# A change to a kernel

A Trainium2 kernel in Tile. Each change is traced through the code before it is run; then its result is given, and at the end why.

## The inputs

From the reference program:

~~~python
D_MODEL = 1024
BATCH = 1
SEQ = 1024
DEPTH = 1
GRID_W = 64
CTX_LEN = 256
N_HEADS = 8
QK_NOPE_DIM = 64
QK_ROPE_DIM = 32
V_HEAD_DIM = 64
Q_LORA_RANK = 256
KV_LORA_RANK = 128
ATTN_WIDTH = N_HEADS * V_HEAD_DIM
MLA_IN_WIDTH = Q_LORA_RANK + KV_LORA_RANK + QK_ROPE_DIM
ROPE_BASE = 10000.0
SOFTMAX_SCALE = (QK_NOPE_DIM + QK_ROPE_DIM) ** -0.5
Q_BLOCK = 128
SSM_WIDTH = D_MODEL - ATTN_WIDTH
SSM_GROUP = 16
N_SSM_GROUPS = SSM_WIDTH // SSM_GROUP
SSM_STATE = 64
DT_MIN = 0.001
DT_MAX = 0.1
IN_PROJ_WIDTH = MLA_IN_WIDTH + SSM_WIDTH
MIX_WIDTH = ATTN_WIDTH + SSM_WIDTH
N_EXPERT_GROUPS = 4
EXPERTS_PER_GROUP = 8
N_EXPERTS = N_EXPERT_GROUPS * EXPERTS_PER_GROUP
EXPERT_TOP_K = 2
D_FF_EXPERT = 256
ALPHA = (2 * DEPTH) ** 0.25
BETA = (8 * DEPTH) ** -0.25
EPS = 1e-6
kernel_name = "hymba_mla_s5_hmoe_deepnorm_dit"
_first_inputs = setup_inputs
_narrow_inputs = setup_inputs
~~~

The reference program's inputs, by name, type and shape:

~~~text
x: float32 [1, 1024, 1024]
c: float32 [1, 1024]
ctx: float32 [1, 256, 1024]
c_ctx: float32 [1024]
w_ada: float32 [1, 1024, 6144]
b_ada: float32 [1, 6144]
w_in: float32 [1, 1024, 928]
q_norm_g: float32 [1, 256]
kv_norm_g: float32 [1, 128]
w_uq: float32 [1, 256, 768]
w_ukv: float32 [1, 128, 1024]
ssm_a_re: float32 [1, 2, 32, 64]
ssm_a_im: float32 [1, 2, 32, 64]
ssm_log_dt: float32 [1, 2, 32]
ssm_b_re: float32 [1, 2, 32, 64, 16]
ssm_b_im: float32 [1, 2, 32, 64, 16]
ssm_c_re: float32 [1, 2, 32, 16, 64]
ssm_c_im: float32 [1, 2, 32, 16, 64]
ssm_d: float32 [1, 512]
w_glu: float32 [1, 512, 512]
b_glu: float32 [1, 512]
gn_attn_g: float32 [1, 512]
gn_ssm_g: float32 [1, 512]
w_o: float32 [1, 1024, 1024]
ln1_g: float32 [1, 1024]
ln1_b: float32 [1, 1024]
w_router_group: float32 [1, 1024, 4]
b_router_group: float32 [1, 4]
w_router_expert: float32 [1, 1024, 32]
b_router_expert: float32 [1, 32]
w_exp_gate: float32 [1, 32, 1024, 256]
w_exp_up: float32 [1, 32, 1024, 256]
w_exp_down: float32 [1, 32, 256, 1024]
ln2_g: float32 [1, 1024]
ln2_b: float32 [1, 1024]
~~~

## The kernel

This version passes the check below. Parts that the changes do not touch are left out, as marked.

~~~python
import math
from contextlib import ExitStack
import numpy as np
import concourse.bass as bass
import concourse.tile as tile
from concourse import mybir
F32 = mybir.dt.float32
F32R = mybir.dt.float32r
BF = mybir.dt.bfloat16
I32 = mybir.dt.int32
AF = mybir.ActivationFunctionType
OP = mybir.AluOpType
AX = mybir.AxisListType
D = 1024
NT = 1024
NC = 256
H = 8
NOPE, ROPE, VD = 64, 32, 64
G, P, HG = 32, 64, 16
T = 8
NE = 32
FF = 256
ALPHA = 2.0 ** 0.25
EPS = 1e-6
# ... lines 25 to 32 stand in the diff
class Mem:
    def __init__(self, base, n):
        self.base, self.n = base, n
        self.tensors = {}
        self.free_ = [[0, n, 0]]
        self.live = {}
        self.t = 0
        self.names = {}
    def _fit(self, n):
        c = [b for b in self.free_ if b[1] >= n]
# ... lines 43 to 46 left out
    def alloc(self, n, name="", end=False):
        n = (n + 31) // 32 * 32
        best = None if end else self._fit(n)
        if best is None:
# ... lines 51 to 63 left out
            if end:
                s = fit[-1][0] + fit[-1][1] - n
                keep = []
                for b in self.free_:
                    lo, hi = max(b[0], s), min(b[0] + b[1], s + n)
# ... lines 69 to 90 left out
    def tensor(self, nc, s, n, dt):
        k = (self.base + 4 * s, n, dt)
        if k not in self.tensors:
            self.tensors[k] = nc.alloc_sbuf_tensor_at(f"m{k[0]}_{n}_{'r' if dt is F32R else 'f'}", [128, n], dt,
                                                      offset=k[0])
        return self.tensors[k][:]
    def zone(self, n, name="", end=False):
        s = self.alloc(n, name, end)
        z = Mem(self.base + 4 * s, n)
        z.tensors, z.s = self.tensors, s
        return z
# ... lines 102 to 107 stand in the diff
class Buf:
    def __init__(self, nc, mem, shape, name="", end=False):
        self.nc, self.mem, self.shape = nc, mem, shape
        self.n = int(np.prod(shape))
        self.s = mem.alloc(self.n, name, end)
    def _view(self, dt):
        v = self.mem.tensor(self.nc, self.s, self.n, dt)
        if len(self.shape) > 1:
            names = "abcdef"[:len(self.shape)]
            v = v.rearrange(f"p ({' '.join(names)}) -> p {' '.join(names)}",
                            **{c: k for c, k in zip(names[1:], self.shape[1:])})
        return v
    @property
    def f(self):
        return self._view(F32)
# ... lines 123 to 128 left out
    def free(self):
        self.mem.free(self.s)
def layout(x, c, ctx, c_ctx, w_ada, b_ada, w_in, q_norm_g, kv_norm_g, w_uq, w_ukv,
# ... lines 132 to 169 left out
    ld = np.broadcast_to(np.asarray(ssm_log_dt)[0][:, None, :], (2, P, G)).reshape(128, G)
    a["s5p"] = np.stack([dp(ssm_a_re), dp(ssm_a_im), ld], 1)
    br, bi = (np.asarray(v)[0].transpose(0, 2, 1, 3).reshape(128, G, HG) for v in (ssm_b_re, ssm_b_im))
    cr, ci = (np.asarray(v)[0].transpose(0, 3, 1, 2).reshape(128, G, HG) for v in (ssm_c_re, ssm_c_im))
    a["s5b"] = np.stack([br, bi, cr, ci], 1)
    dd = np.zeros((4, 32, 8), f)
# ... lines 176 to 190 left out
    a["wx"] = np.concatenate([gu.reshape(NE, 8, 128, 2 * FF).transpose(0, 2, 1, 3).reshape(NE, 128, 16 * FF),
                              np.asarray(w_exp_down)[0].reshape(NE, 2, 128, D).transpose(0, 2, 1, 3)
                              .reshape(NE, 128, 2 * D)], -1)
# ... lines 194 to 196 left out
    a["cst"] = np.concatenate([
        np.eye(128, dtype=f),
        (pi[:, None] < pi[None, :]).astype(f),
        np.broadcast_to(pi[None, :], (128, 128)),
        i16.reshape(128, 16),
# ... lines 202 to 208 stand in the diff
    base = (nc.sbuf_base + 127) // 128 * 128
    NW = (nc.sbuf_usable_end - base) // 512 * 128
    nc.alloc_sbuf_tensor("arena", [128, NW + (base - nc.sbuf_base + 3) // 4], F32)
    pp = ctx.enter_context(tc.tile_pool(name="pp", bufs=1, space=bass.MemoryType.PSUM))
    dr = ctx.enter_context(tc.tile_pool(name="dr", bufs=1, space=bass.MemoryType.DRAM))
    mem = Mem(base, NW)
# ... lines 215 to 220 stand in the diff
        def __call__(self):
            self.i += 1
            return self.items[self.i % len(self.items)]
    def cp(o, i, scale=1.0):
        A.activation(o, i, AF.Copy, scale=scale)
    def tt(o, x, y, op, e=None):
        (e or V).tensor_tensor(o, x, y, op=op)
    def split(lo_r, raw, hi_r, hi_f):
        cp(hi_r, raw)
        tt(lo_r, raw, hi_f, OP.subtract)
    def mm3(o, lh, ll, rh, rl, start, stop_):
        PE.matmul(o, lh, rh, start=start, stop=False)
        PE.matmul(o, lh, rl, start=False, stop=False)
        PE.matmul(o, ll, rh, start=False, stop=stop_)
    cst = buf(128 * 3 + 16 + 32 + 1, name="cst", end=True)
    SP.dma_start(cst.f, a["cst"])
    ident, tri, slot, i16, e32, pidx = (cst.f[:, 0:128], cst.f[:, 128:256], cst.f[:, 256:384],
# ... lines 238 to 245 left out
    ones = buf(128, name="ones", end=True)
    V.memset(ones.f, 1.0)
    def powmh(o, i):
        Gp.tensor_tensor(o, i, mhalf.to_broadcast(list(i.shape)), op=OP.pow)
    Ud = dr.tile([T, 512, 192], F32, name="Ud")
    Kd = dr.tile([HG, G, 240], F32, name="Kd")
    Rd = dr.tile([128, G, 2, 128], F32, name="Rd")
    Gd = dr.tile([T, 512, 128], F32, name="Gd")
# ... lines 254 to 259 stand in the diff
        nonlocal a8, rS
        s5p = buf(3, G, name="s5p", zone=z5)
        s5b = buf(4, G, HG, name="s5b", zone=z5)
        A.dma_start(s5p.f, a["s5p"])
        A.dma_start(s5b.f, a["s5b"])
        rS = Ring([5, 6])
        z = buf(16, G, name="s5z", zone=z5)
        are, aim, ldt = (s5p.f[:, i] for i in range(3))
        dt, mag, ang, kk, sn, co, rd, nr, cre, cim, t0, t1 = (z.f[:, i] for i in range(12))
        pw = buf(9, 2, G, name="pw", zone=z5)
# ... lines 270 to 274 left out
        V.tensor_scalar(kk, kk, 12582912.0, None, op0=OP.subtract)
# ... lines 276 to 279 left out
        A.activation(co, ang, AF.Sin, scale=0.5)
# ... lines 281 to 335 left out
        st = []
# ... lines 337 to 343 left out
        for gc in range(8):
# ... lines 345 to 347 left out
            pr_, pi_ = (pq.f[:, :, i, gs].rearrange("p j g -> p g j")[:, :, :, None].to_broadcast([128, 4, 8, HG])
# ... lines 349 to 369 left out
            pr_, pi_ = (pr.f[:, :, i, gs].rearrange("p j g -> p g j")[:, :, :, None].to_broadcast([128, 4, 9, HG])
# ... lines 371 to 419 left out
    def ada_half(hf):
        rows = slice(64 * hf, 64 * hf + 64)
# ... lines 422 to 433 left out
        pv = ps[:, b, 0:256].rearrange("p (q j r) -> p j q r", q=4, j=2)
# ... lines 435 to 441 left out
    def split_win(q):
        for kk in range(2):
            lo, hi = win[q, kk]
            split(lo.r, lo.f, hi.r, hi.g)
    rope = buf(NT, name="rope", end=True)
    wr = buf(8, 36, name="wr", end=True)
    brt = buf(36, name="br", end=True)
    blocks = [("cT", 0, 256, 1), ("xT", 0, 512, 0), ("xT", 512, 512, 0)]
    xb = {}
    def load_x(i, k0=0, k1=8):
        nm, o, n, st = blocks[i]
# ... lines 453 to 458 left out
    def split_x(i, ks):
        nm, o, n, st = blocks[i]
# ... lines 461 to 485 left out
    def finish(i, ft, b):
        nm, o, n, st = blocks[i]
        o_ = ps[:, b, :n]
# ... lines 489 to 553 left out
    for w_ in wa.items:
# ... lines 555 to 573 left out
    for _ in s5:
        pass
    rS = Ring(list(range(8)))
    cqn = [[(buf(512, name="cqn_lo", end=True), buf(512, name="cqn_hi", end=True)) for _ in range(2)] for _ in range(2)]
    ckn = [(buf(n, name="ckn_lo", end=True), buf(n, name="ckn_hi", end=True)) for n in (512, 512, 256)]
    kr = buf(NT + NC, name="kr", end=True)
# ... lines 580 to 608 left out
    for ft in range(8):
# ... lines 610 to 615 left out
        if ft % 2:
            for kk in range(2):
                for w_ in win.pop((ft // 2, kk)):
                    w_.free()
        if ft == 3:
            U = buf(G, 192, name="U", end=True)
            for s in range(T):
                SP.dma_start(U.f[s * HG:(s + 1) * HG], Ud[s].rearrange("(g h) n -> h g n", h=HG))
            wkv_l, wkv_h = buf(D, name="wkv_l", end=True), buf(D, name="wkv_h", end=True)
            SP.dma_start(wkv_l.f, a["wukv"])
    free_x(2)
    wuq_l, wuq_h = ([buf(D, name="wuq", end=True) for _ in range(2)] for _ in range(2))
# ... lines 628 to 633 stand in the diff
        return Wc.f[:, n] if n < 32 else Wl.f[:, n - 32]
    for gc in range(4):
        wi = wis[gc]
        for gl in range(8):
            g = 8 * gc + gl
            b = rS()
            for ri in range(2):
                o = slice(ri * 160, ri * 160 + 160)
                PE.matmul(ps[0:64, b, o], wi.f[:, gl, ri, 0:64], U.f[:, g, 0:160], start=True, stop=True)
                PE.matmul(ps[64:128, b, o], wi.f[:, gl, ri, 64:128], U.f[:, g, 32:192][:, ::-1],
                          start=True, stop=True)
            src = ps[:, b, 0:320].rearrange("p (r n) -> p r n", r=2)
            for w_, c0, n in ((Wc, 0, 32), (Wl, 32, 128)):
                dst = w_.f[:, :, :, g].rearrange("p n r -> p r n")
                if g % 2:
                    cp(dst, src[:, :, c0:c0 + n])
                else:
                    V.tensor_copy(dst, src[:, :, c0:c0 + n])
        wi.free()
    U.free()
    swp = buf(2, 2, G, name="scan", end=True)
    swv = buf(2, 2, G, name="scan")
    for n in range(1, 160):
        e, sw = (V, swv) if n < NV else (Gp, swp)
        tt(sw.f, Wn(n - 1)[:, None].to_broadcast([128, 2, 2, G]), a8.f, OP.mult, e)
        tt(Wn(n), Wn(n), sw.f[:, 0], OP.add, e)
        tt(Wn(n), Wn(n), sw.f[:, 1, ::-1], OP.add, e)
# ... lines 661 to 667 stand in the diff
    identr = buf(128, name="identr", end=True)
    cp(identr.r, ident)
    NK = (NT + NC) // 128
    v = buf(NK, 512, name="v", end=True)
    ring2 = Ring([(0, 1), (2, 3), (4, 5)])
    ring1 = Ring([6, 7])
    def ck(o, n):
        lo, hi = ckn[o // 512]
        return hi.r[:, o % 512:o % 512 + n], lo.r[:, o % 512:o % 512 + n]
    for kt in range(NK):
        b = ring1()
        mm3(ps[:, b, :], *ck(kt * 128, 128), wkv_h.r[:, 512:], wkv_l.r[:, 512:], True, True)
        cp(v.f[:, kt], ps[:, b, :])
    NB = 2
    kh = [buf(NT + NC, name="kh", end=True) for _ in range(NB)]
    kl = [buf(NT + NC, name="kl", end=True) for _ in range(NB)]
    for i in range(NB):
        cp(kh[i].r[64:96], kr.f[64:96])
        tt(kl[i].r[64:96], kr.f[64:96], kh[i].g[64:96], OP.subtract)
# ... lines 687 to 692 stand in the diff
    def prep(h):
        i = h % NB
        hs = slice(h * 64, h * 64 + 64)
        d = ring2()
        pk = ps[0:64, d[0]:d[0] + 2, :]
        for hf in range(2):
            mm3(pk[:, hf], wkv_h.r[:, hs], wkv_l.r[:, hs], *ck(hf * 512, 512), True, True)
        pkf = pk.rearrange("p a b -> p (a b)")
        cp(kh[i].r[0:64, 0:NT], pkf)
        tt(kl[i].r[0:64, 0:NT], pkf, kh[i].g[0:64, 0:NT], OP.subtract)
# ... lines 703 to 712 left out
        for hf in range(2):
            for k in range(2):
                w_ = slice(h * 128, h * 128 + 128)
                lo, hi = cqn[k][hf]
# ... lines 717 to 726 left out
        for q in range(8):
            if q % 4 == 0:
# ... lines 729 to 733 left out
                V.reduce_max(mx.f[:, 1, q:q + 4], ps[:, d[0]:d[0] + 2, :].rearrange("p a (b n) -> p (a b) n", b=2),
                             axis=AX.X)
# ... lines 736 to 764 left out
    def attend(h, filler):
# ... lines 766 to 802 left out
        for _ in filler:
            pass
        bs = ring2()[0]
        for hf in range(2):
# ... lines 807 to 821 left out
        rows = slice((h % 2) * 64, (h % 2) * 64 + 64)
        for hf in range(2):
            A.activation(attn[h // 2].f[rows, hf * 512:hf * 512 + 512], o.f[hf * 64:hf * 64 + 64], AF.Identity,
                         scale=ga_c[hf * 64:hf * 64 + 64, h:h + 1])
        for w_ in (r, o, t, x, xh):
            w_.free()
    for _ in prep(0):
# ... lines 829 to 832 left out
    for w_ in [kh[0], kl[0], wkv_l, wkv_h] + wuq_l + wuq_h + [w_ for q in ckn + cqn[0] + cqn[1] for w_ in q]:
        w_.free()
    def readout():
# ... lines 836 to 847 left out
        for gq in range(8):
# ... lines 849 to 871 left out
            if gq % 2:
                g32.append(buf(NT, name="g"))
                SP.dma_start(g32[-1].f.rearrange("p (t c) -> p t c", t=T),
                             Gd[:, gq // 2 * 128:gq // 2 * 128 + 128].rearrange("t f c -> f t c"))
            yield
        for w_ in (M, U, Wl):
            w_.free()
    g32, wgl, wgh = [], [], []
# ... lines 880 to 885 stand in the diff
        split(wgl[k].r, wgl[k].f, wgh[k].r, wgh[k].g)
    sqs = buf(NT, name="sqs")
    gl_, gh = [], []
    for k in range(4):
        A.activation(g32[k].f, g32[k].f, AF.Gelu_apprx_tanh)
        gl_.append(buf(NT, name="g_lo")), gh.append(buf(NT, name="g_hi"))
        cp(gh[k].r, g32[k].f)
        tt(gl_[k].r, g32[k].f, gh[k].g, OP.subtract)
    for ft in range(4):
        b0, b1 = rS(), rS()
        sg = buf(NT, name="sg")
        for hf, b in ((0, b0), (1, b1)):
# ... lines 898 to 901 left out
            A.activation(sg.f[:, cs_], ps[:, b, :], AF.Sigmoid, bias=bg_c[:, ft:ft + 1])
        tt(g32[ft].f, g32[ft].f, sg.f, OP.mult)
        sg.free()
        sq = sqs if ft == 0 else buf(NT, name="sq")
        A.activation(sq.f, g32[ft].f, AF.Square)
        if ft:
            tt(sqs.f, sqs.f, sq.f, OP.add, Gp)
            sq.free()
# ... lines 910 to 915 stand in the diff
        for hf in range(2):
            j = 2 * row + hf
            PE.matmul(ps[:, d[hf], :], sel.f[:, j], mod.f[:, g], start=True, stop=True)
# ... lines 919 to 925 left out
    sh_f = bcast(1, 1)
    sc_f = bcast(0, 2)
    g_f = bcast(1, 2)
    sel.free(), mod.free()
    lnv = [buf(NT, name="lnv") for _ in range(2)]
    for i in range(2):
        SP.dma_start(lnv[i].f, a["lnv"][i:i + 1, :].to_broadcast([128, NT]))
    l1g, l1b = (w_.f for w_ in lnv)
    t = buf(NT, name="t")
    tt(t.f, l1b, sc_f.f, OP.mult)
    tt(sh_f.f, sh_f.f, l1b, OP.add)
    tt(sh_f.f, sh_f.f, t.f, OP.add)
    V.scalar_tensor_tensor(sc_f.f, sc_f.f, 1.0, l1g, op0=OP.add, op1=OP.mult)
    V.tensor_scalar(l1g, l1g, ALPHA, None, op0=OP.mult)
# ... lines 940 to 945 stand in the diff
        SP.dma_start(lo.f, a["wo"][k])
        tt(lo.f, lo.f, g_a.f, OP.mult, Gp if k % 4 == 3 else V)
        split(lo.r, lo.f, hi.r, hi.g)
        wol.append(lo), woh.append(hi)
    g_a.free()
    rst = buf(2, 8, name="rst")
    b, b2 = rS(), rS()
    for i in range(8):
        r0 = 64 * (i // 4)
        PE.matmul(ps[:, b if i < 4 else b2, i:i + 1], sqa.f[r0:r0 + 64, (i % 4) * 128:(i % 4) * 128 + 128],
# ... lines 956 to 965 left out
    ah = [buf(NT, name="a_hi") for _ in range(4)]
    for j in range(4):
        split(attn[j].r, attn[j].f, ah[j].r, ah[j].g)
    xa = []
    rD = Ring([(0, 1), (2, 3), (4, 5), (6, 7)])
    for i in range(8):
        ts_ = slice(i * 128, i * 128 + 128)
        xa.append(buf(NT, name="xa"))
        SP.dma_start(xa[i].f, a["xn"][:, i])
        cp(xa[i].f, xa[i].f, scale=ALPHA)
        d = rD()
        for hf in range(2):
            ns = slice(hf * 512, hf * 512 + 512)
            for k in range(4):
                mm3(ps[:, d[hf], :], ah[k].r[:, ts_], attn[k].r[:, ts_], woh[k].r[:, ns], wol[k].r[:, ns],
# ... lines 981 to 1006 stand in the diff
        n = int(np.prod(shape))
        v = w.mem.tensor(nc, w.s, w.n, F32).bitcast(BF)[:, 0:n]
# ... lines 1009 to 1025 stand in the diff
    bS = 7
    def route(i0, i1):
        n = i1 - i0
# ... lines 1029 to 1116 stand in the diff
            w.free()
    Td = dr.tile([128, 3, NX], I32, name="Td")
# ... lines 1119 to 1139 stand in the diff
        inc, inc2, exc = tmp(NE), tmp(NE), tmp(NE)
        V.tensor_copy(inc, ext)
        for k in (1, 2, 4, 8, 16):
# ... lines 1143 to 1180 stand in the diff
            ns = slice(hf * 512, hf * 512 + 512)
# ... lines 1182 to 1236 stand in the diff
            for k in range(4):
                PE.transpose(ps[:, z, k * 128:(k + 1) * 128], it.h.f[:, (4 * z + k) * 128:(4 * z + k + 1) * 128], ident)
        for z in range(2):
            hh, hl = buf(4, 128, name="hT_h"), buf(4, 128, name="hT_l")
            cp(hh.r.rearrange(f2), ps[:, z])
            tt(hl.r.rearrange(f2), ps[:, z], hh.g.rearrange(f2), OP.subtract)
            it.hh.append(hh), it.hl.append(hl)
    def gate_up(it):
        b = rAU()
        for k in range(8):
            z, c_ = k // 4, k % 4
            w_ = slice(k % 2 * 512, k % 2 * 512 + 512)
            mm3(ps[:, b, :], it.hh[z].r[:, c_], it.hl[z].r[:, c_], it.hi[k // 2].r[:, w_], it.lo[k // 2].r[:, w_],
                k == 0, k == 7)
        it.b = b
        for w_ in it.hh + it.hl + it.lo[:4] + it.hi[:4]:
            w_.free()
    def act(it):
        s_, it.z = buf(FF, name="silu"), buf(FF, name="z")
        A.activation(s_.f, ps[:, it.b, 0:FF], AF.Silu)
        V.scalar_tensor_tensor(it.z.f, ps[:, it.b, FF:], it.gt, s_.f, op0=OP.mult, op1=OP.mult)
        s_.free()
    def z_t(it):
        for k in range(2):
            PE.transpose(ps[:, 6, k * 128:(k + 1) * 128], it.z.f[:, k * 128:(k + 1) * 128], ident)
        it.z.free()
        it.zh, it.zl = buf(2, 128, name="zh"), buf(2, 128, name="zl")
# ... lines 1264 to 1270 stand in the diff
            b = rY()
            for k in range(2):
                mm3(ps[:, b, :], it.zh.r[:, k], it.zl.r[:, k], it.hi[4 + k].r[:, ns], it.lo[4 + k].r[:, ns],
                    k == 0, k == 1)
            it.by.append(b)
# ... lines 1276 to 1326 stand in the diff
    nreg = nc.values_load(nx.f[0:1].bitcast(I32), min_val=0, max_val=NX - 1)
    xi = buf(4, name="xi")
# ... lines 1329 to 1336 stand in the diff
        act(it)
        z_t(it)
        down(it)
        store(it)
    xi.free()
    for w_ in hg.items:
        w_.free()
    ys = []
    for i in range(8):
        y = buf(NT, name="y0"), buf(NT, name="y1")
        for k in range(2):
            SP.dma_start(y[k].f, Yd[k * NT + i * 128:k * NT + i * 128 + 128])
        ys.append(y)
    for i in range(8):
        y0, y1 = ys[i]
# ... lines 1352 to 1365 stand in the diff
_INS = ["x", "c", "ctx", "c_ctx", "w_ada", "b_ada", "w_in", "q_norm_g", "kv_norm_g", "w_uq", "w_ukv",
        "ssm_a_re", "ssm_a_im", "ssm_log_dt", "ssm_b_re", "ssm_b_im", "ssm_c_re", "ssm_c_im", "ssm_d",
        "w_glu", "b_glu", "gn_attn_g", "gn_ssm_g", "w_o", "ln1_g", "ln1_b",
        "w_router_group", "b_router_group", "w_router_expert", "b_router_expert",
        "w_exp_gate", "w_exp_up", "w_exp_down", "ln2_g", "ln2_b"]
def kernel(**inputs):
    import concourse.bacc as bacc
    from concourse.bass_utils import run_bass_kernel_spmd
# ... lines 1374 to 1381 left out
~~~

## The check

Each version is built for the chip and then run in the instruction-level simulator with its race detector on. The run must end, and the outputs must be finite and agree with the reference within bounds. A version can fail by a data race, a semaphore race, a deadlock, NaN or inf, wrong values, a read of memory that it has not written, or a refusal by the build. The simulator fills memory that was never written with NaN and refuses most reads of bytes that still belong to an earlier tile. Tile gives a tile its slot at its first write; tiles of one tag take their slots in the order in which the code first writes them, while other ready work may be reordered; a deadlock over slots is found when the kernel is built. The race detector takes semaphore waits and drains, with what follows from them, as order. Queue order serves between TensorE's matmuls and transposes, except in the row-tile case below; on another engine it does not order a compute instruction's write after an earlier compute instruction's read, whatever the distance. It also counts as data races, when nothing orders them, two engines on one PSUM bank and 32-partition quadrant, reads included; two matmuls from different row tiles of one tiling mode into one bank and quadrant; and two Pool instructions in which different Q7 cores both read or both write the same 16 partitions, the cores being counted from each operand's start partition. A wait on an engine's compute instruction covers its earlier compute instructions. Most reads of SBUF or PSUM bytes last written under another tensor's name are refused, padding included.

## Change 1, to the kernel above

~~~diff
--- before.py
+++ after.py
@@ -25,8 +25,10 @@
 SCALE = (NOPE + ROPE) ** -0.5
 GRID_W = 64
 AGE = 6
-NZR = 3584
-RG = ((0, 6), (6, 8))
+NZR = 4096
+RES1, RESA, RESB, RESC = 8, 10, 10, 1
+NPA, NRS = 4, 6
+RG = ((0, 4), (4, 8))
 NZ5 = 24 * 1024
 NQ = 4
 NV = 33
@@ -102,6 +104,13 @@
     def drop(self, z):
         assert not z.live, z.names
         self.free(z.s)
+    def room(self, n):
+        c, e, k = 0, -1, 0
+        for b in sorted(self.free_):
+            k = k + b[1] if b[0] == e else b[1]
+            c += k // n - (k - b[1]) // n if b[0] == e else k // n
+            e = b[0] + b[1]
+        return c
     def free(self, s):
         self.t += 1
         self.free_.append([s, self.live.pop(s), self.t])
@@ -202,7 +211,7 @@
         np.broadcast_to(np.arange(32, dtype=f)[None], (128, 32)),
         pi[:, None]], 1)
     return {k: np.ascontiguousarray(v, dtype=f) for k, v in a.items()}
-def body(ctx, tc, a, out):
+def body(ctx, tc, a, out, dump=None, stop=99):
     nc = tc.nc
     V, A, Gp, PE, SP = nc.vector, nc.scalar, nc.gpsimd, nc.tensor, nc.sync
     ctx.enter_context(tc.manual_schedule(engines={mybir.EngineType.SP}))
@@ -215,6 +224,9 @@
     ps = pp.tile([128, 8, 512], F32, name="ps")
     def buf(*shape, name="", end=False, zone=None):
         return Buf(nc, zone or mem, shape, name, end)
+    if dump is None:
+        def dump(*_):
+            pass
     class Ring:
         def __init__(self, items):
             self.items, self.i = items, -1
@@ -254,6 +266,14 @@
     Wid = dr.tile([128, G, 2, 128], F32, name="Wid")
     Hd = dr.tile([NT, D], F32, name="Hd")
     Yd = dr.tile([2 * NT, D], F32, name="Yd")
+    class later_on:
+        def __init__(self, n):
+            self.n = n
+        def __enter__(self):
+            self.p = tc.cur_priority
+            tc.cur_priority = self.p + self.n
+        def __exit__(self, *_):
+            tc.cur_priority = self.p
     a8 = rS = None
     z5 = mem.zone(NZ5, "z5")
     def s5_setup():
@@ -628,6 +648,9 @@
     for k in range(2):
         SP.dma_start(wuq_l[k].f, a["wuq"][k])
     ccl.free(), sig.free(), shx.free(), scx.free()
+    dump("kr", kr.f[64:96], (32, NT + NC))
+    if stop <= 1:
+        return
     Wl = buf(128, 2, G, name="Wl", end=True)
     Wc = buf(32, 2, G, name="Wc", end=True)
     def Wn(n):
@@ -661,7 +684,11 @@
     swv.free()
     xc = buf(2, G, name="xc", end=True)
     V.tensor_copy(xc.f, Wn(31))
+    dump("Xc", Wc.f, (128, 32, 2, G))
+    dump("Xl", Wl.f, (128, 128, 2, G))
     Wc.free()
+    if stop <= 2:
+        return
     split(wkv_l.r, wkv_l.f, wkv_h.r, wkv_h.g)
     for k in range(2):
         split(wuq_l[k].r, wuq_l[k].f, wuq_h[k].r, wuq_h[k].g)
@@ -687,6 +714,7 @@
         cp(kh[i].r[96:97, :], kr.f[64:65], scale=0.0)
         V.tensor_scalar(kh[i].r[96:97, :], kh[i].g[96:97, :], 1.0, None, op0=OP.add)
     kr.free()
+    dump("v", v.f, (128, NK, 512))
     attn = []
     sqa = buf(512, name="sqa")
     qh, ql = {}, {}
@@ -880,6 +908,10 @@
     attend(H - 1, readout())
     for w_ in [kh[1], kl[1], rope, identr, v]:
         w_.free()
+    for j in range(4):
+        dump(f"attn{j}", attn[j].f, (128, NT))
+    if stop <= 3:
+        return
     for k in range(4):
         wgl.append(buf(512, name="wglu_l")), wgh.append(buf(512, name="wglu_h"))
         SP.dma_start(wgl[k].f, a["wglu"][k])
@@ -910,6 +942,8 @@
         V.tensor_scalar(g32[ft].f, g32[ft].f, gs_c[:, ft:ft + 1], None, op0=OP.mult)
     for w_ in gl_ + gh + wgl + wgh:
         w_.free()
+    if stop <= 4:
+        return
     def bcast(row, g, e=None):
         r = buf(NT, name="bc")
         d = ring2()
@@ -940,6 +974,23 @@
     V.tensor_scalar(l1b, l1b, ALPHA, None, op0=OP.mult)
     t.free()
     G2, B2, A1, C1 = sc_f.f, sh_f.f, l1g, l1b
+    gT, bT = buf(8, 128, name="gT"), buf(8, 128, name="bT")
+    for w_, o in ((G2, gT), (B2, bT)):
+        d = ring2()
+        for k in range(8):
+            PE.transpose(ps[:, d[k // 4], k % 4 * 128:k % 4 * 128 + 128], w_[:, k * 128:k * 128 + 128], ident)
+        cp(o.f.rearrange("p k n -> p (k n)"), ps[:, d[0]:d[0] + 2, :].rearrange("p a n -> p (a n)"))
+    wsum = buf(36, name="wsum", end=True)
+    b = rS()
+    for k in range(8):
+        PE.matmul(ps[:, b, 0:36], bT.f[:, k], wr.f[:, k], start=k == 0, stop=k == 7)
+    tt(brt.f, brt.f, ps[:, b, 0:36], OP.add)
+    tt(wr.f, wr.f, gT.f[:, :, 0:36], OP.mult)
+    b = rS()
+    for k in range(8):
+        PE.matmul(ps[:, b, 0:36], ones.f, wr.f[:, k], start=k == 0, stop=k == 7)
+    V.tensor_copy(wsum.f, ps[:, b, 0:36])
+    gT.free(), bT.free()
     wol, woh = [], []
     for k in range(8):
         lo, hi = buf(D, name="wo_l"), buf(D, name="wo_h")
@@ -981,26 +1032,47 @@
                     k == 0, k == 3)
         V.scalar_tensor_tensor(xa[i].f, ps[:, d[0]:d[0] + 2, :].rearrange("p a n -> p (a n)"), rst.f[:, 0, i:i + 1],
                                xa[i].f, op0=OP.mult, op1=OP.add)
-    for w_ in ah + attn:
+    for w_ in ah + attn + wol[:4] + woh[:4]:
         w_.free()
-    rD = Ring([(0, 1), (2, 3)])
     shi = [buf(NT, name="s_hi") for _ in range(4)]
     for j in range(4):
         split(g32[j].r, g32[j].f, shi[j].r, shi[j].g)
-    def norm(x, n):
-        st = buf(3, 6, name="bn")
-        for q in range(2):
-            V.bn_stats(st.f[:, q], x[:, q * 512:q * 512 + 512])
-        V.bn_aggr(st.f[:, 2, 0:2], st.f[:, 0:2].rearrange("p a b -> p (a b)"))
-        V.tensor_scalar(st.f[:, 2, 1:2], st.f[:, 2, 1:2], EPS, None, op0=OP.add)
-        powmh(st.f[:, 2, 2:3], st.f[:, 2, 1:2])
-        V.tensor_scalar(n, x, st.f[:, 2, 0:1], st.f[:, 2, 2:3], op0=OP.subtract, op1=OP.mult)
-        st.free()
     NX, NXS = 16, 1
+    n_it = NE + NXS
+    f2 = "p a b -> p (a b)"
+    class Item:
+        def __init__(self):
+            self.lo, self.hi = [], [None] * 6
+    def piece(it, w, q, e=SP):
+        it.lo.append(buf(NT, name="w_lo"))
+        e.dma_start(it.lo[q].f, w[:, q * NT:(q + 1) * NT])
+    its, todo = {}, [(j, q) for j in range(n_it) for q in range(6)]
+    def pump(reserve, must=-1, n=99, e=SP):
+        while todo:
+            j, q = todo[0]
+            if j > must and (mem.room(NT) <= reserve or n <= 0):
+                break
+            todo.pop(0)
+            n -= 1
+            if not q:
+                it = its.setdefault(j, Item())
+                it.w = a["wx"][j] if j < NE else None
+                if j >= NE:
+                    er = e.value_load(Ed[0:1, j - NE:j - NE + 1], min_val=0, max_val=NE - 1)
+                    it.w = a["wx"][bass.ds(er, 1)].rearrange("o p f -> (o p) f")
+            piece(its[j], its[j].w, q, e)
+    def wsplit(it, qs, e=None):
+        for q in qs:
+            it.hi[q] = buf(NT, name="w_hi")
+            cp(it.hi[q].r, it.lo[q].f)
+            tt(it.lo[q].r, it.lo[q].f, it.hi[q].g, OP.subtract, e)
     NI = NE + NX
     zr = mem.zone(NZR, "zr", end=True)
+    lasting = []
     def rbuf(*shape):
-        return buf(*shape, name="rt", zone=zr)
+        w = buf(*shape, name="rt", zone=zr)
+        lasting.append(w)
+        return w
     def bc(ap, *shape):
         return ap.to_broadcast([128, *shape])
     def bf(w, *shape):
@@ -1009,17 +1081,18 @@
         names = "abcd"[:len(shape)]
         return v.rearrange(f"p ({' '.join(names)}) -> p {' '.join(names)}", **dict(zip(names[1:], shape[1:])))
     L = rbuf(8, 36)
-    oh, rk, ei = buf(2, 8, NE, name="oh", end=True), rbuf(2, 8), rbuf(2, 8)
+    oh, rk = buf(2, 8, NE, name="oh", end=True), rbuf(2, 8)
     w3 = rbuf(5, 8)
     w3b = bf(w3, 5, 2, 8)
-    Ct = [bf(rbuf(NE // 2), NE) for _ in range(9)]
+    Ab = bf(rbuf(8, NE // 2), 8, NE)
     trib, onesb, slotb = (bf(rbuf(64), 128) for _ in range(3))
     V.tensor_copy(trib, tri)
     V.tensor_copy(onesb, ones.f)
     V.tensor_copy(slotb, slot)
-    V.memset(Ct[0], 0.0)
-    V.tensor_scalar(w3b[:, 0].rearrange("p a b -> p (a b)"), bc(pidx, 16), 1.0, None, op0=OP.add)
-    V.tensor_copy(w3b[:, 1].rearrange("p a b -> p (a b)"), e32[:, 0:16])
+    V.tensor_scalar(w3b[:, 0].rearrange(f2), bc(pidx, 16), 1.0, None, op0=OP.add)
+    V.tensor_copy(w3b[:, 1].rearrange(f2), e32[:, 0:16])
+    e64 = rbuf(8)
+    V.tensor_scalar(e64.f, e32[:, 0:8], 64.0, None, op0=OP.add)
     Rr = Ring([rbuf(64) for _ in range(4)])
     Bv = buf(16, 5, NE // 2, name="Bv", end=True)
     Bvb = bf(Bv, 16, 5, NE)
@@ -1029,88 +1102,95 @@
         T_ = slice(i0, i1)
         tr = []
         def tmp(*shape):
-            w = rbuf(*shape)
+            w = buf(*shape, name="rt", zone=zr)
             tr.append(w)
             return w.f
-        def first_max(x, m_, iota):
-            m, k, o = tmp(n), tmp(n, m_), tmp(n, m_)
+        def first_max(x, m_, m, o):
+            k, ix = tmp(n, m_), tmp(n)
             V.reduce_max(m, x, axis=AX.X)
+            yield
             tt(k, x, bc(m[:, :, None], n, m_), OP.is_equal)
-            V.tensor_scalar(k, k, -64.0, 64.0, op0=OP.mult, op1=OP.add)
-            tt(k, k, bc(iota[:, None, :], n, m_), OP.add)
-            ix = tmp(n)
+            yield
+            V.scalar_tensor_tensor(k, k, -64.0, bc(e64.f[:, None, 0:m_], n, m_), op0=OP.mult, op1=OP.add)
+            yield
             V.tensor_reduce(ix, k, axis=AX.X, op=OP.min)
-            tt(o, bc(iota[:, None, :], n, m_), bc(ix[:, :, None], n, m_), OP.is_equal)
-            return m, ix, o
+            yield
+            tt(o, bc(e32[:, None, 0:m_], n, m_), bc(ix[:, :, None], n, m_), OP.is_equal)
+            yield
         gl4 = L.f[:, T_, 0:4]
-        gm, gi, gsel = first_max(gl4, 4, e32[:, 0:4])
-        ex, gw = tmp(n, 4), tmp(n)
-        sel8, el = tmp(n, 4, 8), tmp(n, 8)
-        tt(sel8, L.f[:, T_, 4:36].rearrange("p i (g e) -> p i g e", g=4), bc(gsel[:, :, :, None], n, 4, 8), OP.mult)
-        V.reduce_sum(el, sel8.rearrange("p i g e -> p i e g"), axis=AX.X)
-        m1, i1_, oh1 = first_max(el, 8, e32[:, 0:8])
-        el2 = tmp(n, 8)
-        V.scalar_tensor_tensor(el2.rearrange("p a b -> p (a b)"), oh1.rearrange("p a b -> p (a b)"), -3.0e38,
-                               el.rearrange("p a b -> p (a b)"), op0=OP.mult, op1=OP.add)
-        m2, i2_, _ = first_max(el2, 8, e32[:, 0:8])
-        for c_, i_ in ((0, i1_), (1, i2_)):
-            V.scalar_tensor_tensor(ei.f[:, c_, T_], gi, 8.0, i_, op0=OP.mult, op1=OP.add)
-        for c_ in range(2):
-            tt(oh.f[:, c_, T_], bc(ei.f[:, c_, T_, None], n, NE), bc(e32[:, None, :], n, NE), OP.is_equal)
-        Ab = rbuf(n, NE // 2)
-        tr.append(Ab)
-        Ab_ = bf(Ab, n, NE)
-        tt(Ab_, oh.f[:, 0, T_], oh.f[:, 1, T_], OP.add)
-        for i in range(n):
-            tt(Ct[i0 + i + 1], Ct[i0 + i], Ab_[:, i], OP.add)
-        b = 6
-        for i in range(n):
-            o = ps[:, b, i * NE:(i + 1) * NE]
-            PE.matmul(o, trib, Ab_[:, i], start=True, stop=False)
-            PE.matmul(o, onesb, Ct[i0 + i], start=False, stop=True)
-        pr_ = ps[:, b, 0:n * NE].rearrange("p (a b) -> p a b", a=n)
+        gm, gsel, ex, gw = tmp(n), tmp(n, 4), tmp(n, 4), tmp(n)
+        yield from first_max(gl4, 4, gm, gsel)
         tt(ex, gl4, bc(gm[:, :, None], n, 4), OP.subtract)
         A.activation(ex, ex, AF.Exp)
-        V.reduce_sum(gw, ex, axis=AX.X)
-        V.reciprocal(gw, gw)
-        wt = tmp(2, n)
-        x2, den = tmp(n), tmp(n)
+        sel8, el, el2, o1, o2 = tmp(n, 4, 8), tmp(n, 8), tmp(n, 8), tmp(n, 8), tmp(n, 8)
+        tt(sel8, L.f[:, T_, 4:36].rearrange("p i (g e) -> p i g e", g=4), bc(gsel[:, :, :, None], n, 4, 8), OP.mult)
+        yield
+        V.reduce_sum(el, sel8.rearrange("p i g e -> p i e g"), axis=AX.X)
+        yield
+        m1, m2 = tmp(n), tmp(n)
+        yield from first_max(el, 8, m1, o1)
+        V.scalar_tensor_tensor(el2.rearrange(f2), o1.rearrange(f2), -3.0e38, el.rearrange(f2), op0=OP.mult, op1=OP.add)
+        yield
+        yield from first_max(el2, 8, m2, o2)
+        wt, x2, den = tmp(2, n), tmp(n), tmp(n)
         tt(x2, m2, m1, OP.subtract)
         A.activation(x2, x2, AF.Exp)
+        for c_, o_ in ((0, o1), (1, o2)):
+            tt(oh.f[:, c_, T_].rearrange("p i (g e) -> p i g e", g=4), bc(gsel[:, :, :, None], n, 4, 8),
+               bc(o_[:, :, None, :], n, 4, 8), OP.mult)
+        V.reduce_sum(gw, ex, axis=AX.X)
+        tt(Ab[:, T_], oh.f[:, 0, T_], oh.f[:, 1, T_], OP.add)
+        V.reciprocal(gw, gw)
+        yield
+        for i in range(i0, i1):
+            o = ps[:, 6, (i - i0) * NE:(i - i0 + 1) * NE]
+            PE.matmul(o, trib, Ab[:, i], start=True, stop=i == 0)
+            for k in range(i):
+                PE.matmul(o, onesb, Ab[:, k], start=False, stop=k == i - 1)
         V.tensor_scalar(den, x2, 1.0, None, op0=OP.add)
+        yield
         V.reciprocal(den, den)
+        yield
         tt(wt[:, 0], den, gw, OP.mult)
+        yield
         tt(wt[:, 1], wt[:, 0], x2, OP.mult)
-        for k in range(3):
-            V.tensor_copy(w3b[:, 2 + k, :, T_], wt)
-            if k < 2:
-                tt(wt, wt, w3b[:, 2 + k, :, T_], OP.subtract)
+        yield
+        pr_ = ps[:, 6, 0:n * NE].rearrange("p (a b) -> p a b", a=n)
         pm = tmp(2, n, NE)
         for c_ in range(2):
-            for k in range(5):
-                tt(Bvb[:, 8 * c_ + i0:8 * c_ + i1, k], oh.f[:, c_, T_], bc(w3b[:, k, c_, T_, None], n, NE), OP.mult,
-                   Gp if k == 1 else V)
             tt(pm[:, c_], oh.f[:, c_, T_], pr_, OP.mult)
-            V.reduce_sum(rk.f[:, c_, T_], pm[:, c_], axis=AX.X)
-            for i in range(i0, i1):
+        V.tensor_copy(w3b[:, 2, :, T_], wt)
+        yield
+        V.reduce_sum(rk.f[:, :, T_], pm, axis=AX.X)
+        for k in (3, 4):
+            tt(wt, wt, w3b[:, k - 1, :, T_], OP.subtract)
+            yield
+            V.tensor_copy(w3b[:, k, :, T_], wt)
+            yield
+        for k in range(5):
+            for c_ in range(2):
+                tt(Bvb[:, 8 * c_ + i0:8 * c_ + i1, k], oh.f[:, c_, T_], bc(w3b[:, k, c_, T_, None], n, NE), OP.mult)
+            yield
+        for i in range(i0, i1):
+            for c_ in range(2):
                 Rb = bf(Rr(), 128)
                 V.tensor_scalar(Rb, slotb, rk.f[:, c_, i:i + 1], None, op0=OP.is_equal)
-                PE.matmul(ps[:, bS, 0:5 * NE], Rb, Bvb[:, 8 * c_ + i].rearrange("p a b -> p (a b)"),
+                PE.matmul(ps[:, bS, 0:5 * NE], Rb, Bvb[:, 8 * c_ + i].rearrange(f2),
                           start=i == 0 and c_ == 0, stop=i == 7 and c_ == 1)
+            yield
         for w in tr:
             w.free()
     gate, idx, dst = (buf(NI, name="slots", end=True) for _ in range(3))
     def slots(b, n, o):
-        f2 = "p a b -> p (a b)"
-        S, big, fi, fd = rbuf(5, n), rbuf(n), rbuf(n), rbuf(n)
-        V.tensor_copy(S.f.rearrange(f2), ps[:, b, 0:5 * n])
+        S, big, fi, fd = (buf(*s_, name="rt", zone=zr) for s_ in ((5, n), (n,), (n,), (n,)))
+        P_ = ps[:, b, 0:5 * n].rearrange("p (a b) -> p a b", a=5)
+        V.tensor_copy(S.f, P_)
+        V.scalar_tensor_tensor(fd.f, S.f[:, 1], 128.0, S.f[:, 0], op0=OP.mult, op1=OP.add)
         V.tensor_scalar(big.f, S.f[:, 0], 0.0, 1.0e6, op0=OP.is_equal, op1=OP.mult)
-        V.scalar_tensor_tensor(fd.f, S.f[:, 1], 128.0, S.f[:, 0], op0=OP.mult, op1=OP.add)
-        V.tensor_scalar(fd.f, fd.f, -1.0, None, op0=OP.add)
-        V.tensor_scalar(fi.f, fd.f, 1024.0, -1024.0, op0=OP.is_ge, op1=OP.mult)
-        tt(fi.f, fi.f, fd.f, OP.add)
-        tt(idx.f[:, o:o + n].bitcast(I32), fi.f, big.f, OP.add)
-        tt(dst.f[:, o:o + n].bitcast(I32), fd.f, big.f, OP.add)
+        V.tensor_scalar(fi.f, fd.f, 1025.0, -1024.0, op0=OP.is_ge, op1=OP.mult)
+        V.scalar_tensor_tensor(fd.f, fd.f, -1.0, big.f, op0=OP.add, op1=OP.add)
+        tt(idx.f[:, o:o + n].bitcast(I32), fi.f, fd.f, OP.add)
+        V.tensor_copy(dst.f[:, o:o + n].bitcast(I32), fd.f)
         tt(gate.f[:, o:o + n], S.f[:, 2], S.f[:, 3], OP.add)
         tt(gate.f[:, o:o + n], gate.f[:, o:o + n], S.f[:, 4], OP.add)
         for w in (S, big, fi, fd):
@@ -1119,21 +1199,24 @@
     Ed = dr.tile([1, NX], I32, name="Ed")
     nx = buf(1, name="nx", end=True)
     def overflow():
-        f2 = "p a b -> p (a b)"
         tr = []
         def tmp(*shape):
-            w = rbuf(*shape)
+            w = buf(*shape, name="rt", zone=zr)
             tr.append(w)
             return w.f
         cnt, ext, jj = tmp(NE), tmp(NE), tmp(2, 8)
-        PE.matmul(ps[:, bS, 0:NE], onesb, Ct[8], start=True, stop=True)
-        V.tensor_copy(cnt, ps[:, bS, 0:NE])
+        for i in range(8):
+            PE.matmul(ps[:, bS, 0:NE], onesb, Ab[:, i], start=i == 0, stop=i == 7)
         V.memset(jj, 0.0)
         V.memset(ext, 0.0)
+        yield
+        V.tensor_copy(cnt, ps[:, bS, 0:NE])
         for j in range(1, 8):
             V.scalar_tensor_tensor(jj.rearrange(f2), rk.f.rearrange(f2), 128.0 * j, jj.rearrange(f2),
                                    op0=OP.is_ge, op1=OP.add)
             V.scalar_tensor_tensor(ext, cnt, 128.0 * j, ext, op0=OP.is_gt, op1=OP.add)
+            if j % 2:
+                yield
         rkx, q_ = tmp(2, 8), tmp(2, 8)
         V.scalar_tensor_tensor(rkx.rearrange(f2), jj.rearrange(f2), -128.0, rk.f.rearrange(f2),
                                op0=OP.mult, op1=OP.add)
@@ -1143,38 +1226,54 @@
             V.tensor_copy(inc2, inc)
             tt(inc2[:, k:], inc[:, k:], inc[:, :NE - k], OP.add)
             inc, inc2 = inc2, inc
+            yield
         tt(exc, inc, ext, OP.subtract)
         pm = tmp(2, 8, NE)
         for c_ in range(2):
             tt(pm[:, c_], oh.f[:, c_], bc(exc[:, None, :], 8, NE), OP.mult)
+        yield
         V.reduce_sum(q_, pm, axis=AX.X)
         tt(q_, q_, jj, OP.add)
         V.tensor_scalar(jj, jj, 0.0, None, op0=OP.is_gt)
         tt(q_, q_, jj, OP.mult)
         V.tensor_scalar(q_, q_, -1.0, None, op0=OP.add)
-        ohx, Bx = rbuf(16, NX // 2), rbuf(16, 5, NX // 2)
+        yield
+        ohx, Bx = (buf(*s_, name="rt", zone=zr) for s_ in ((16, NX // 2), (16, 5, NX // 2)))
         tr.append(ohx), tr.append(Bx)
         ohxb, Bxb = bf(ohx, 16, NX), bf(Bx, 16, 5, NX)
         tt(ohxb, bc(q_.rearrange(f2)[:, :, None], 16, NX), bc(e32[:, None, 0:NX], 16, NX), OP.is_equal)
         for k in range(5):
             tt(Bxb[:, :, k], ohxb, bc(w3b[:, k].rearrange(f2)[:, :, None], 16, NX), OP.mult)
-        for i in range(16):
-            Rb = bf(Rr(), 128)
-            V.tensor_scalar(Rb, slotb, rkx.rearrange(f2)[:, i:i + 1], None, op0=OP.is_equal)
-            PE.matmul(ps[:, bS, 0:5 * NX], Rb, Bxb[:, i].rearrange(f2), start=i == 0, stop=i == 15)
+            if k % 2:
+                yield
+        for i in range(0, 16, 4):
+            for k in range(i, i + 4):
+                V.tensor_scalar(bf(Rr(), 128), slotb, rkx.rearrange(f2)[:, k:k + 1], None, op0=OP.is_equal)
+            yield
+            for k in range(i, i + 4):
+                PE.matmul(ps[:, bS, 0:5 * NX], bf(Rr.items[(Rr.i + 1 + k) % 4], 128), Bxb[:, k].rearrange(f2),
+                          start=k == 0, stop=k == 15)
+        yield
         slots(bS, NX, NE)
-        ci, exf, exe = tmp(NX, NE), tmp(NX), rbuf(NX)
-        tr.append(exe)
+        yield
+        ci, exf, exe = tmp(NX, NE), tmp(NX), tmp(NX)
         tt(ci, bc(inc[:, None, :], NX, NE), bc(e32[:, 0:NX, None], NX, NE), OP.is_le)
+        yield
         V.reduce_sum(exf, ci, axis=AX.X)
-        V.tensor_scalar(exe.f.bitcast(I32), exf, float(NE - 1), None, op0=OP.min)
+        V.tensor_scalar(exe.bitcast(I32), exf, float(NE - 1), None, op0=OP.min)
         V.tensor_scalar(nx.f.bitcast(I32), inc[:, NE - 1:NE], -float(NXS), 0.0, op0=OP.add, op1=OP.max)
+        yield
+        yield
         for k, w_ in enumerate((idx, dst, gate)):
             SP.dma_start(Td[:, k], w_.f[:, NE:].bitcast(I32))
-        SP.dma_start(Ed, exe.f[0:1].bitcast(I32))
-        for w in tr:
+        SP.dma_start(Ed, exe[0:1].bitcast(I32))
+        for w in tr + lasting:
             w.free()
-    for i in range(8):
+        mem.drop(zr)
+        oh.free(), Bv.free()
+    hg = Ring([buf(NT, name="hg") for _ in range(2)])
+    rAU, rY, rD = Ring([2, 3]), Ring([4, 5]), Ring([(0, 1), (2, 3)])
+    def mm(i):
         ts_ = slice(i * 128, i * 128 + 128)
         d = rD()
         for hf in range(2):
@@ -1182,55 +1281,58 @@
             for k in range(4):
                 mm3(ps[:, d[hf], :], shi[k].r[:, ts_], g32[k].r[:, ts_], woh[4 + k].r[:, ns], wol[4 + k].r[:, ns],
                     k == 0, k == 3)
-        x = xa[i]
-        V.scalar_tensor_tensor(x.f, ps[:, d[0]:d[0] + 2, :].rearrange("p a n -> p (a n)"), rst.f[:, 1, i:i + 1],
-                               x.f, op0=OP.mult, op1=OP.add)
-        norm(x.f, x.f)
+        return d
+    def evac(i, d):
+        V.scalar_tensor_tensor(xa[i].f, ps[:, d[0]:d[0] + 2, :].rearrange("p a n -> p (a n)"), rst.f[:, 1, i:i + 1],
+                               xa[i].f, op0=OP.mult, op1=OP.add)
+    def turn(i):
+        hT = buf(8, 128, name="hT")
+        for z in range(2):
+            for k in range(4 * z, 4 * z + 4):
+                PE.transpose(ps[:, 4 + z, k % 4 * 128:k % 4 * 128 + 128], xa[i].f[:, k * 128:k * 128 + 128], ident)
+            cp(hT.f[:, 4 * z:4 * z + 4].rearrange("p k n -> p (k n)"), ps[:, 4 + z, :])
+        return hT
+    def logits(i, hT):
+        for k in range(8):
+            PE.matmul(ps[:, 6, 0:36], hT.f[:, k], wr.f[:, k], start=k == 0, stop=k == 7)
+        hT.free()
+    def stats(x, between=()):
+        st = buf(4, 6, name="bn")
+        for q in range(2):
+            V.bn_stats(st.f[:, q], x[:, q * 512:q * 512 + 512])
+        V.bn_aggr(st.f[:, 2, 0:2], st.f[:, 0:2].rearrange("p a b -> p (a b)"))
+        V.tensor_scalar(st.f[:, 2, 1:2], st.f[:, 2, 1:2], EPS, None, op0=OP.add)
+        powmh(st.f[:, 2, 2:3], st.f[:, 2, 1:2])
+        for f in between:
+            f()
+        V.scalar_tensor_tensor(st.f[:, 3, 0:1], st.f[:, 2, 0:1], -1.0, st.f[:, 2, 2:3], op0=OP.mult, op1=OP.mult)
+        return st, st.f[:, 2, 2:3], st.f[:, 3, 0:1]
+    def take(i):
+        _, rs, nm = sts_[i]
+        V.scalar_tensor_tensor(L.f[:, i], ps[:, 6, 0:36], rs, brt.f, op0=OP.mult, op1=OP.add)
+        V.scalar_tensor_tensor(L.f[:, i], wsum.f, nm, L.f[:, i], op0=OP.mult, op1=OP.add)
+    def rows_out(i):
+        st, rs, nm = sts_[i]
         h = buf(NT, name="h")
-        tt(h.f, x.f, G2, OP.mult)
+        A.activation(xa[i].f, xa[i].f, AF.Identity, scale=rs, bias=nm)
+        tt(h.f, xa[i].f, G2, OP.mult)
         tt(h.f, h.f, B2, OP.add)
-        tt(x.f, x.f, A1, OP.mult, Gp)
-        tt(x.f, x.f, C1, OP.add, Gp)
-        SP.dma_start(Hd[ts_], h.f)
-        d = (4, 5)
-        for k in range(8):
-            PE.transpose(ps[:, d[k // 4], (k % 4) * 128:(k % 4) * 128 + 128], h.f[:, k * 128:k * 128 + 128], ident)
-        hT = buf(8, 128, name="hT")
-        cp(hT.f.rearrange("p k n -> p (k n)"), ps[:, d[0]:d[0] + 2, :].rearrange("p a n -> p (a n)"))
-        b = 6
-        for k in range(8):
-            PE.matmul(ps[:, b, 0:36], hT.f[:, k], wr.f[:, k], start=k == 0, stop=k == 7)
-        tt(L.f[:, i], ps[:, b, 0:36], brt.f, OP.add)
-        hT.free(), h.free()
-        for r in RG:
-            if r[1] == i + 1:
-                route(*r)
-    for w_ in shi + g32 + wol + woh + lnv + [sc_f, sh_f, rst]:
-        w_.free()
-    slots(bS, NE, 0)
-    hg = Ring([buf(NT, name="hg") for _ in range(2)])
-    for w_ in hg.items:
-        Gp.memset(w_.f, 0.0)
-    rAU, rY = Ring([2, 3]), Ring([4, 5])
-    f2 = "p a b -> p (a b)"
-    class Item:
-        pass
-    def load(w, ix, ds_, gt):
-        it = Item()
-        it.ds, it.gt, it.w = ds_, gt, w
-        it.lo, it.hi = [], [None] * 6
+        SP.dma_start(Hd[i * 128:i * 128 + 128], h.f)
+        if i == 0:
+            dump("h0", h.f, (128, NT))
+        h.free(), st.free()
+    def residual(i):
+        tt(xa[i].f, xa[i].f, A1, OP.mult, Gp)
+        tt(xa[i].f, xa[i].f, C1, OP.add, Gp)
+    def rows(j):
+        it = its.setdefault(j, Item())
+        it.ds, it.gt = dst.f[:, j:j + 1].bitcast(I32), gate.f[:, j:j + 1]
+        gather(it, idx.f[:, j:j + 1].bitcast(I32))
+    def gather(it, ix):
         it.h = hg()
-        for q in range(6):
-            it.lo.append(buf(NT, name="w_lo"))
-            SP.dma_start(it.lo[q].f, w[:, q * NT:(q + 1) * NT])
         Gp.indirect_dma_start(out=it.h.f, out_offset=None, in_=Hd,
                               in_offset=bass.IndirectOffsetOnAxis(ap=ix, axis=0),
                               bounds_check=NT - 1, oob_is_err=False)
-        return it
-    def wsplit(it, qs):
-        for q in qs:
-            it.hi[q] = buf(NT, name="w_hi")
-            split(it.lo[q].r, it.lo[q].f, it.hi[q].r, it.hi[q].g)
     def h_t(it):
         it.hh, it.hl = [], []
         for z in range(2):
@@ -1264,7 +1366,6 @@
         cp(it.zh.r.rearrange(f2), ps[:, 6, 0:256])
         tt(it.zl.r.rearrange(f2), ps[:, 6, 0:256], it.zh.g.rearrange(f2), OP.subtract)
     def down(it):
-        it.y = buf(NT, name="y")
         it.by = []
         for hf in range(2):
             ns = slice(hf * 512, hf * 512 + 512)
@@ -1276,51 +1377,103 @@
         for w_ in [it.zh, it.zl] + it.lo[4:] + it.hi[4:]:
             w_.free()
     def store(it):
+        y = buf(NT, name="y")
         for hf in range(2):
             ns = slice(hf * 512, hf * 512 + 512)
-            tt(it.y.f[:, ns], ps[:, it.by[hf], :], g_f.f[:, ns], OP.mult)
-        st = Gp.indirect_dma_start(out=Yd, out_offset=bass.IndirectOffsetOnAxis(ap=it.ds, axis=0), in_=it.y.f,
+            tt(y.f[:, ns], ps[:, it.by[hf], :], g_f.f[:, ns], OP.mult)
+        st = Gp.indirect_dma_start(out=Yd, out_offset=bass.IndirectOffsetOnAxis(ap=it.ds, axis=0), in_=y.f,
                                    in_offset=None, bounds_check=2 * NT - 1, oob_is_err=False)
-        it.y.free()
+        y.free()
         for o_ in sts:
             tc.declare_no_dep(st.ins, o_.ins, reason="rows of other assignments")
         sts.append(st)
-    sts = []
-    n_it = NE + NXS
-    its = {}
-    def ld(j):
-        if j < n_it:
-            if j < NE:
-                w = a["wx"][j]
-            else:
-                er = SP.value_load(Ed[0:1, j - NE:j - NE + 1], min_val=0, max_val=NE - 1)
-                w = a["wx"][bass.ds(er, 1)].rearrange("o p f -> (o p) f")
-            its[j] = load(w, idx.f[:, j:j + 1].bitcast(I32), dst.f[:, j:j + 1].bitcast(I32), gate.f[:, j:j + 1])
-    ld(0)
-    ld(1)
-    wsplit(its[0], range(4))
-    h_t(its[0])
-    for j in range(n_it + 1):
-        it, nx_, pv = its.get(j), its.get(j + 1), its.get(j - 1)
-        if it:
-            gate_up(it)
-        ld(j + 2)
-        if nx_:
-            wsplit(nx_, range(0, 2))
-            h_t(nx_)
-        if it:
-            act(it)
-        if pv:
-            down(pv)
-        if nx_:
-            wsplit(nx_, range(2, 4))
-        if it:
-            z_t(it)
-            wsplit(it, range(4, 6))
-        if pv:
-            store(pv)
-        if j == 2:
-            overflow()
+    sts, sts_ = [], {}
+    def steps(g, n=1):
+        for _ in range(n):
+            next(g, None)
+    with tc.manual_schedule():
+        for w_ in hg.items:
+            Gp.memset(w_.f, 0.0)
+        pump(RES1)
+        dd, hTs = {}, {}
+        ra = route(*RG[0])
+        for s in range(9):
+            if s < 8:
+                dd[s] = mm(s)
+            if s == 7:
+                for w_ in shi + g32 + wol[4:] + woh[4:] + [rst]:
+                    w_.free()
+                pump(0, n=NPA)
+            if s > 0:
+                i = s - 1
+                evac(i, dd[i])
+                hTs[i] = turn(i)
+                if s > 1 and s < 8:
+                    logits(i - 1, hTs[i - 1])
+                fill = []
+                if s > 1:
+                    fill.append(lambda: take(i - 1))
+                sts_[i] = stats(xa[i].f, fill if s < 8 else [lambda: steps(ra, 99)])
+                if s == 8:
+                    logits(7, hTs[7])
+                    take(7)
+                elif s > 1:
+                    rows_out(i - 1)
+                if s == 7:
+                    logits(6, hTs[6])
+                    take(6)
+                if i + 1 >= RG[0][1]:
+                    steps(ra, NRS)
+                if 3 <= s < 7 and len(its[0].lo) > s - 3:
+                    wsplit(its[0], [s - 3], Gp)
+        for _ in ra:
+            pass
+        rb = route(*RG[1])
+        steps(rb, 5)
+        rows_out(6)
+        steps(rb, 5)
+        rows_out(7)
+        for _ in rb:
+            pass
+        slots(bS, NE, 0)
+        sc_f.free(), sh_f.free()
+        rows(0)
+        rows(1)
+        pump(RESA, 0)
+        wsplit(its[0], [q for q in range(4) if its[0].hi[q] is None])
+        h_t(its[0])
+        ov = overflow()
+        for j in range(n_it + 1):
+            it, nx_, pv = its.get(j), its.get(j + 1), its.get(j - 1)
+            if it:
+                gate_up(it)
+            pump(RESB, j + 2)
+            if j + 2 < n_it:
+                rows(j + 2)
+            if nx_:
+                wsplit(nx_, range(0, 3))
+            if it:
+                act(it)
+            if nx_:
+                h_t(nx_)
+            if pv:
+                down(pv)
+            if nx_:
+                wsplit(nx_, range(3, 4))
+            if it:
+                wsplit(it, range(4, 6))
+                z_t(it)
+            if pv:
+                store(pv)
+            if 2 <= j < 10:
+                residual(j - 2)
+            if j >= 2:
+                steps(ov)
+            pump(RESC)
+        for _ in ov:
+            pass
+    for w_ in lnv:
+        w_.free()
     ln2 = [buf(NT, name="ln2") for _ in range(2)]
     for i in range(2):
         SP.dma_start(ln2[i].f, a["lnv"][2 + i:3 + i, :].to_broadcast([128, NT]))
@@ -1329,8 +1482,11 @@
     with tc.For_i(0, nreg, 1) as i:
         er = SP.value_load(Ed[0:1, bass.ds(i + NXS, 1)], min_val=0, max_val=NE - 1)
         SP.dma_start(xi.f[:, 0:3].bitcast(I32), Td[:, :, bass.ds(i + NXS, 1)].rearrange("p a b -> p (a b)"))
-        it = load(a["wx"][bass.ds(er, 1)].rearrange("o p f -> (o p) f"), xi.f[:, 0:1].bitcast(I32),
-                  xi.f[:, 1:2].bitcast(I32), xi.f[:, 2:3])
+        it = Item()
+        for q in range(6):
+            piece(it, a["wx"][bass.ds(er, 1)].rearrange("o p f -> (o p) f"), q)
+        it.ds, it.gt = xi.f[:, 1:2].bitcast(I32), xi.f[:, 2:3]
+        gather(it, xi.f[:, 0:1].bitcast(I32))
         h_t(it)
         wsplit(it, range(6))
         gate_up(it)
@@ -1352,14 +1508,8 @@
         x = xa[i]
         tt(y0.f, y0.f, y1.f, OP.add, Gp)
         tt(x.f, x.f, y0.f, OP.add)
-        st = buf(4, 6, name="bn")
-        for q in range(2):
-            V.bn_stats(st.f[:, q], x.f[:, q * 512:q * 512 + 512])
-        V.bn_aggr(st.f[:, 2, 0:2], st.f[:, 0:2].rearrange("p a b -> p (a b)"))
-        V.tensor_scalar(st.f[:, 2, 1:2], st.f[:, 2, 1:2], EPS, None, op0=OP.add)
-        powmh(st.f[:, 2, 2:3], st.f[:, 2, 1:2])
-        V.scalar_tensor_tensor(st.f[:, 3, 0:1], st.f[:, 2, 0:1], -1.0, st.f[:, 2, 2:3], op0=OP.mult, op1=OP.mult)
-        A.activation(x.f, x.f, AF.Identity, scale=st.f[:, 2, 2:3], bias=st.f[:, 3, 0:1])
+        st, rs, nm = stats(x.f)
+        A.activation(x.f, x.f, AF.Identity, scale=rs, bias=nm)
         tt(x.f, x.f, ln2[0].f, OP.mult)
         tt(x.f, x.f, ln2[1].f, OP.add, Gp if i % 2 else V)
         SP.dma_start(out[:, i], x.f)
~~~

### Trace

1. The diff, hunk by hunk:
 - Constants: `NZR` 3584 to 4096 words; `RG = ((0, 6), (6, 8))` becomes `((0, 4), (4, 8))`; new `NPA, NRS = 4, 6` and reserves.
 - `Mem.room` counts free blocks. `dump`/`stop` hooks and `later_on` are added.
 - After the layer-norm products: `gT`, `bT`, `wsum`; `brt` and `wr` are rewritten in place; banks come from `ring2` and `rS`.
 - `norm` goes. Half of `wol`/`woh` is freed early.
 - Router buffers: `ei` and `Ct` go; `Ab`, `e64`, `lasting` come in zone `zr`.
 - `route` and `overflow` become generators. `slots` is reordered.
 - The eight-row loop splits into `mm`, `evac`, `turn`, `logits`, `take`, `rows_out` under `tc.manual_schedule()`, on banks 0-3, 4/5, 6 and 7.
 - The expert loop is reordered. The dynamic loop uses `piece` and `gather`. The final norm uses `stats`.

2. Hooks: can `dump` or `stop` alter the run? With `dump=None` the inner `def dump(*_): pass` serves, and `stop=99` is above every `stop <= 4`. `later_on` is not entered in any printed line. No effect.

3. Folding the norm into the router: is the algebra right? The logits of h = n*G2 + B2, with n = x*rs + nm, are rs*(x·(G2 wr)) + nm*sum(G2 wr) + B2·wr + br. `brt` gains the `bT` product from the unscaled `wr`, and only then comes `tt(wr.f, wr.f, gT.f[:, :, 0:36], OP.mult)`. `gT` is a transpose of a row-broadcast tile, so each free column holds the same value and a 36-column slice is legal. `ones.f` is written by `V.memset(ones.f, 1.0)`, so `wsum` is the column sum on every partition. `take` applies `rs`, `brt`, then `wsum` with `nm`. The formula matches.

4. Zone `zr` in words, rounded to 32: `L` 288, `rk` 32, `w3` 64, `Ab` 128, three 64s, `e64` 32, `Rr` 256, total 992 of 4096. `overflow` adds `pm` 512, `Bx` 640, `ohx` 128, `ci` 512 and small pieces, about 2300. That fits in 3104. At the drop, `for w in tr + lasting` frees all of it, and `slots` frees its own four buffers. The assertion in `drop` holds.

5. Rank matmuls: `start=True, stop=i == 0`, then `onesb` with `Ab[:, k]` for k < i. For i=0 there is one matmul; for i=3 there are four, the last with `stop=k == i - 1`. The groups are issued one after another in bank 6. A later group's first-matmul flag clears written-bits but not data, so finished ranks stay. For `rb`, `Ab[:, 0:4]` must exist from `ra`, and `for _ in ra: pass` precedes it.

6. `Rr` indices in `overflow`: with `Rr.i` = r before a batch, the calls take items r+1 to r+4. Afterwards `(Rr.i + 1 + k) % 4` is (r+5+k) mod 4, which for k = i+j with i a multiple of 4 is (r+1+j) mod 4. They agree.

7. Now the row pipeline by hand. `take(i)` is the only printed writer of `L.f[:, i]`; `L = rbuf(8, 36)` has no memset.
 - s=0: `mm(0)` only.
 - s=1, i=0: `evac(0)`, `turn(0)`, `stats` with an empty `fill`.
 - s=2, i=1: `logits(0)`, and inside `stats` `take(0)`; then `rows_out(0)`.
 - s=3, i=2: `logits(1)`, `take(1)`.
 - s=4, i=3: `logits(2)`, `take(2)`, `rows_out(2)`.
 - s=5, i=4: `logits(3)`, `take(3)`.
 - s=7, i=6: `logits(5)`, `take(5)`, then `logits(6)`, `take(6)`.
 - s=8, i=7: `logits(7)`, `take(7)`.
 The lambda's `i` is called within the same trip, so late binding does not shift the row.

8. When does `ra` start? `ra = route(*RG[0])` makes a generator and runs nothing. The start is `if i + 1 >= RG[0][1]: steps(ra, NRS)` with `RG[0][1]` = 4. It first holds at i=3, that is s=4. At that point `L` has rows 0, 1 and 2 only.

9. Does the first step touch row 3? `route(0, 4)` sets `T_ = slice(0, 4)` and `gl4 = L.f[:, T_, 0:4]`, then enters `first_max(gl4, 4, gm, gsel)`. Its first instruction is `V.reduce_max(m, x, axis=AX.X)` over all four rows, issued before any `yield`. So row 3, columns 0:4 (words 108 to 111 of `L`) is read at s=4, while its write comes from `take(3)` at s=5.

10. Could the order be mended elsewhere? The generator's `next` is called at s=4 in Python, so the read is traced before the write; a dependency tracker then sees a write after a read and keeps that order. `tc.manual_schedule()` likewise follows the written order. `NRS` = 6 steps go on at once: `tt(k, x, ...)` reads row 3 again, and the sixth step has passed the `first_max` into `tt(ex, gl4, ...)`, `tt(sel8, L.f[:, T_, 4:36]...)`, which reads columns 4:36 of the same row.

11. Could those bytes hold something valid under `L`'s name? Names are by offset, size and dtype. `wr` also has 288 words, but it is live at another offset. If an earlier buffer covered the place, the bytes were last written under that name, which the check refuses; if none did, they were never written. Either way the read is of bytes that `L` has not written.

12. Later places, briefly. Bank 6 is shared by `logits(3)` at s=5 and `ra`'s rank groups, but `take` reads its 36 columns right after. `Gp.tensor_tensor` in `wsplit` works on SBUF only, so Pool's lack of PSUM access does not bite. `rb` starts after `take(7)`, so rows 4 to 7 are ready. Whole-SBUF space cannot be summed, since several live buffers stand in left-out lines.

13. Weighing: step 9 is certain on every schedule and met at s=4, before the experts run. A build refusal over space remains possible but is not shown. Were the bytes fresh NaN, the refusal of the read still comes before an output. The forecast is a read of unwritten or foreign bytes by the `reduce_max` of `route(0, 4)`.

Verdict before the run: it reads memory that it has not written, or goes out of bounds (chance of passing: 4 in 100).

### Result

The version read memory that it had not written, or went out of bounds.

~~~text
RuntimeError: Attempt to read data for sbuf tensor m98432_288_f_4693 (id: 238) accessed memory that's potentially conflicting with
  - m96384_1024_r_4047 (line 96, 
~~~

## Trying a fix

Steps 8 and 9 hold: m98432_288_f has 288 words, the size of `L`; its bytes lie inside m96384_1024_r, the message's cut second name. The repair must start `ra` after `take(3)`. Likewise `rst` is freed at s=7, yet `evac(6)` and `evac(7)` still read it.

~~~diff
--- before.py
+++ after.py
@@ -1402,5 +1402,5 @@
                 dd[s] = mm(s)
             if s == 7:
-                for w_ in shi + g32 + wol[4:] + woh[4:] + [rst]:
+                for w_ in shi + g32 + wol[4:] + woh[4:]:
                     w_.free()
                 pump(0, n=NPA)
@@ -1408,4 +1408,6 @@
                 i = s - 1
                 evac(i, dd[i])
+                if s == 8:
+                    rst.free()
                 hTs[i] = turn(i)
                 if s > 1 and s < 8:
@@ -1423,5 +1425,5 @@
                     logits(6, hTs[6])
                     take(6)
-                if i + 1 >= RG[0][1]:
+                if i >= RG[0][1]:
                     steps(ra, NRS)
                 if 3 <= s < 7 and len(its[0].lo) > s - 3:
~~~

`ra` now starts at s=5, after `take(3)`. Trips 5 to 7 run 18 steps; the rank groups in bank 6 and their read follow together inside `stats` at s=8, after `take(6)` and before `logits(7)`, so no logits intervene. Holding 32 words of `rst` longer shifts the layout a little. The chief remaining risk is space or a name conflict in parts the first stop hid; it seems smaller than the chance of a pass. Chance of passing: 82 in 100.

The patched version passed the check.

The run confirms that delaying `ra` by one trip cures the fault. It gives up stepping `ra` at `s` = 4; steps 19 onward now fall inside `stats` at `s` = 8. The later `rst.free()` was not tested alone, so it is not proven necessary: whether a new buffer would take those words rests on left-out allocator lines. The patched version was not run on a chip.

## Why change 1 failed

Before the change, `route(*r)` was called only when `r[1] == i + 1`, after that trip had written `L.f[:, i]`, so every row it read was there.

By the code a chip would be harmed too: row 3 would be routed on leftover bytes (not run).

The trace in hindsight. The forecast before the first run was right, by the right cause. Steps 8 and 9 decided it, and they hold. Recounted: row 3 starts at word 3 × 36 = 108; the lasting router buffers total 992 words; six steps of `ra` are five in `first_max` and one that reads columns 4:36. Step 11 left two cases open, unwritten bytes or another tensor's; the message settles the second. Step 12's space doubt rested on left-out lines; the failing version reached the simulator, so the build did not refuse it, and the patched version passed. Step 10 holds by the dependency order alone: the read is traced before the write, and a write after a read of the same bytes is kept in that order.

To carry over. When a straight routine becomes a generator stepped inside a pipelined loop, find the trip that runs each of its steps, the first above all, and check that every row the step reads was written by then, counting the pipeline's lag.
